# A change to a kernel

A Trainium2 kernel in Tile for eight cores. Each change is traced through the code before it is run; then its result is given, and at the end why.

## The inputs

From the reference program:

~~~python
D_MODEL = 1024
BATCH = 1
SEQ = 1024
DEPTH = 1
CTX_LEN = 256
GRID_W = 64
POOL_WIDTH = D_MODEL
POOL_GROUPS = 4
POOL_GROUP_DIM = POOL_WIDTH // POOL_GROUPS
POOL_WINDOWS = (2, 4, 8, 16)
N_HEADS = 16
QK_NOPE = 128
QK_ROPE = 64
V_DIM = 128
Q_LORA = 256
KV_LORA = 128
MLA_WIDTH = N_HEADS * V_DIM
ROPE_THETA = 10000.0
Q_BLOCK = 128
NORM_EPS = 1e-6
IN_SPLITS = (POOL_WIDTH, POOL_WIDTH, Q_LORA, KV_LORA + QK_ROPE, MLA_WIDTH, D_MODEL, D_MODEL)
IN_WIDTH = sum(IN_SPLITS)
kernel_name = "hybrid_pool_mla_prefix_dit_block"
_drawn_inputs = setup_float32
def setup_float32(seed: int = 0) -> dict:
    key = jax.random.key(0)
    ks = jax.random.split(key, 20)
    f32 = jnp.float32
    n = lambda k, shape, s: jax.random.normal(k, shape, f32) * s
    return {
        "x": n(ks[0], (BATCH, SEQ, D_MODEL), 1.0),
        "c": n(ks[1], (BATCH, D_MODEL), 1.0),
        "ctx": n(ks[2], (BATCH, CTX_LEN, D_MODEL), 1.0),
        "c_ctx": n(ks[3], (D_MODEL,), 1.0),
        "ada_w": n(ks[4], (DEPTH, D_MODEL, 3 * D_MODEL), D_MODEL ** -0.5),
        "ada_b": n(ks[5], (DEPTH, 3 * D_MODEL), 0.02),
        "norm_g": 1.0 + n(ks[6], (DEPTH, D_MODEL), 0.05),
        "w_in": n(ks[7], (DEPTH, D_MODEL, IN_WIDTH), D_MODEL ** -0.5),
        "b_gate": n(ks[8], (DEPTH, 2 * D_MODEL), 0.02),
        "w_pool": n(ks[9], (DEPTH, POOL_GROUPS, POOL_GROUP_DIM, POOL_GROUP_DIM), POOL_GROUP_DIM ** -0.5),
        "pool_scale": 1.0 + n(ks[10], (DEPTH, POOL_WIDTH), 0.1),
        "q_norm_g": 1.0 + n(ks[11], (DEPTH, Q_LORA), 0.05),
        "w_qb": n(ks[12], (DEPTH, Q_LORA, N_HEADS * (QK_NOPE + QK_ROPE)), Q_LORA ** -0.5),
        "kv_norm_g": 1.0 + n(ks[13], (DEPTH, KV_LORA), 0.05),
        "w_kvb": n(ks[14], (DEPTH, KV_LORA, N_HEADS * (QK_NOPE + V_DIM)), KV_LORA ** -0.5),
        "w_proj_pool": n(ks[15], (DEPTH, POOL_WIDTH, D_MODEL), POOL_WIDTH ** -0.5),
        "w_proj_mla": n(ks[16], (DEPTH, MLA_WIDTH, D_MODEL), MLA_WIDTH ** -0.5),
        "w_out": n(ks[17], (DEPTH, D_MODEL, D_MODEL), D_MODEL ** -0.5),
        "final_g": 1.0 + n(ks[18], (D_MODEL,), 0.05),
    }
def setup_float32(seed=0):
    import zlib
    import numpy as np
    out = dict(_drawn_inputs(seed))
    spreads = {}
    factors = {'ctx': 8.0,
     'ada_b': 4.093,
     'norm_g': 2.679,
     'b_gate': 8.0,
     'q_norm_g': 8.0,
     'kv_norm_g': 8.0}
    for name, (base, spread) in spreads.items():
        noise = np.random.default_rng([zlib.crc32(name.encode()), seed]).standard_normal(out[name].shape)
        drawn = base * np.exp(spread * noise) if base else spread * noise
        out[name] = __import__('jax').numpy.asarray(drawn.astype(out[name].dtype))
    for name, factor in factors.items():
        out[name] = (out[name] * factor).astype(out[name].dtype)
    return out
def setup_inputs():
    return {k: jnp.asarray(v).astype(jnp.bfloat16) for k, v in setup_float32(0).items()}
~~~

## The kernel

This version passes the check below. Parts that the changes do not touch are left out, as marked.

~~~python
import contextlib
import numpy as np
from concourse import mybir
import concourse.bass as bass
from concourse.libnrt import PhysicalAddress
from concourse.masks import make_identity
from concourse.replica_groups import get_dma_mask_from_physical, logical_to_physical_core_id
F32 = mybir.dt.float32
BF = mybir.dt.bfloat16
F16 = mybir.dt.float16
AF = mybir.ActivationFunctionType
ALU = mybir.AluOpType
AX = mybir.AxisListType
GROUPS = [list(range(8))]
SYNC = (mybir.DependencyClass.Sync, mybir.DependencyReason.DATA)
def input_shard_spec():
    cores = ("core_a", "core_b", "hbm")
    return {
        "ctx": (None, cores, None),
        "ada_w": (None, None, cores),
        "ada_b": (None, cores),
    }
def _tables():
    grid_w, half = 64, 32
    t_row = np.repeat(np.arange(16, dtype=np.float32), grid_w)
    t_col = np.tile(np.arange(grid_w, dtype=np.float32), 16)
# ... lines 27 to 31 left out
    tab = np.zeros((8, 128, 1040), np.float16)
# ... lines 33 to 55 left out
def kernel(tc, ins, outs):
    with contextlib.ExitStack() as es:
        E = mybir.EngineType
        es.enter_context(tc.manual_schedule(engines={E.PE, E.DVE, E.Activation, E.SP, E.Pool}))
        _body(tc, ins, outs, es)
def _body(tc, ins, outs, es):
# ... lines 62 to 64 left out
    w_in = ins["w_in"][0].rearrange("(k p) c -> p k c", p=128)
# ... lines 66 to 70 left out
    psr = es.enter_context(tc.psum_pool(name="psr", bufs=1))
    es0 = contextlib.ExitStack()
    ps0 = es0.enter_context(tc.psum_pool(name="ps0", bufs=5))
    def s_tile(shape, dt, name):
        return ps0.tile(shape, dt, name=name, tag="s")
    vec = sb.tile([16, 128], BF, name="vec")
    vec1 = sb.tile([11, 128], BF, name="vec1")
    vec2 = sb.tile([11, 128], BF, name="vec2")
    def rows(ap):
        return ap.rearrange("(k p) -> k p", p=128)
# ... lines 81 to 84 left out
    ada = wp.tile([128, 8, 384], BF, name="ada", tag="wch")
# ... lines 86 to 88 left out
    xh = sb.tile([48, 1024], BF, name="xh")
    pid = nc.sync.partition_id()
    xo = sb.tile([128, 1024], BF, name="xo")
# ... lines 92 to 96 left out
    wqkv = wp.tile([128, 8, 448], BF, name="wqkv", tag="wch")
    nc.sync.dma_start(out=wqkv[:, 0:4, :], in_=w_in[:, 0:4, 2048:2496])
    nc.sync.dma_start(out=wqkv[:, 4:6, :], in_=w_in[:, 4:6, 2048:2496])
    ones_b = sb.tile([128, 128], BF, name="ones_b")
    nc.vector.memset(ones_b[:], 1.0)
    def po_alloc(shape, dt, name):
        return psr.tile(shape, dt, name=name, tag="po")
    def sm_alloc(shape, dt, name):
        return psr.tile(shape, dt, name=name, tag="sm")
    def dummies(n):
        pdm = psr.tile([128, 128], F32, name="pdm", tag="f")
        for _ in range(n):
            nc.tensor.matmul(pdm[:], lhsT=ones_b[:], rhs=ones_b[:], start=True, stop=True, skip_group_check=True)
    dummies(26)
    idb = sb.tile([128, 128], BF, name="idb")
    make_identity(nc, idb[:])
    mhalf = sb.tile([128, 4], F32, name="mhalf")
    nc.gpsimd.memset(mhalf[:], -0.5)
    warm = sb.tile([128, 1], F32, name="warm")
    nc.scalar.activation(warm[:], mhalf[:, 0:1], AF.Tanh)
    idh = sb.tile([128, 128], F16, name="idh")
    nc.vector.tensor_copy(idh[:], idb[:])
    st = sb.tile([128, 8], F32, name="st")
    nc.vector.memset(st[:], 1.0)
    s3 = sb.tile([128, 4], F32, name="s3")
    nc.vector.memset(s3[:], 1.0)
    ones_h = sb.tile([128, 128], F16, name="ones_h")
# ... lines 124 to 127 left out
    qrp = sb.tile([128, 16, 128], F16, name="qrp")
    cka = sb.tile([128, 10, 129], F16, name="cka")
    nc.gpsimd.memset(qrp[:], 0.0)
    nc.gpsimd.memset(cka[:, :, 128:129], 1.0)
    krx = sb.tile([128, 8, 128], F16, name="krx")
    nc.vector.memset(krx[64:128], 0.0)
    def rsqrt(dst, src, eps=1e-6):
        nc.gpsimd.tensor_scalar(src, src, eps, None, ALU.add)
        nc.gpsimd.tensor_tensor(dst, src, mhalf[:, 0:1], ALU.pow)
    pv = s_tile([128, 16], BF, "pv")
    nc.tensor.transpose(pv[:], vec[:], idb[0:16, 0:16])
    vc = sb.tile([128, 16], F32, name="vc")
    nc.vector.tensor_copy(vc[:], pv[:])
    th = sb.tile([128, 16], F32, name="th")
    nc.scalar.activation(th[:], vc[:], AF.Tanh, scale=0.5)
    nc.vector.tensor_scalar(th[:], th[:], 0.5, 0.5, ALU.mult, ALU.add)
    sc = sb.tile([128, 2, 8], F16, name="sc")
# ... lines 145 to 148 left out
    vc1 = sb.tile([128, 11], F32, name="vc1")
# ... lines 150 to 157 left out
    adm = sb.tile([128, 3, 2], F32, name="adm")
    junk = sb.tile([128, 1024], BF, name="junk")
    junk2 = sb.tile([128, 1024], BF, name="junk2")
# ... lines 161 to 164 left out
    vc2 = sb.tile([128, 11], F32, name="vc2")
    ps_half = sb.tile([128, 8], F32, name="ps_half")
    nc.scalar.activation(junk[:, 512:1024], xo[:, 512:1024], AF.Square, scale=1.0 / 32, accum_out=st[:, 0:1])
    adg = sb.tile([128, 8, 6], F32, name="adg")
    with tc.collective(replica_groups=GROUPS, shared_outs=[adg[:]], sems=1) as cc:
# ... lines 170 to 177 left out
        nc.gpsimd.tensor_tensor(st[:, 3:4], st[:, 1:2], mhalf[:, 0:1], ALU.pow)
        cc.wait_inc(cc.sems[0], inc, acquire=[adg[:]])
    av = adg[:].rearrange("p r (i w) -> p (r i) w", w=2)
    dgh = sb.tile([48, 48], F16, name="dgh")
    dgx = sb.tile([128, 128], F16, name="dgx")
    nc.vector.tensor_scalar(dgx[:], idh[:], st[:, 2:3], None, ALU.mult)
    AB = sb.tile([128, 2, 8, 2], F32, name="AB")
# ... lines 185 to 193 left out
    def held(dma, src):
        tc.add_manual_dep(dma.ins, src.ins.name, mybir.DependencyInfo(*SYNC), reason="exchange goes first")
    held(nc.sync.dma_start(out=wqkv[:, 6:8, :], in_=w_in[:, 6:8, 2048:2496]), adm_i)
    tab = sb.tile([128, 1040], F16, name="tab")
    tab_src = d_tab[bass.ds(pid, 1)].rearrange("r p t -> (r p) t")
    nc.sync.dma_start(out=tab[:, 0:512], in_=tab_src[:, 0:512])
    wqbt, wkvt = [], []
    for g in range(4):
        t = sb.tile([128, 2, 768], BF, name=f"wqb{g}")
        wqbt.append(t)
        t = sb.tile([128, 1024], BF, name=f"wkv{g}")
        wkvt.append(t)
    def load_g0():
        nc.sync.dma_start(out=wqbt[0][:], in_=w_qb[:, :, 0:768])
        nc.sync.dma_start(out=wkvt[0][:], in_=ins["w_kvb"][0][:, 0:1024])
    def load_g(g, after=None):
        d1 = nc.sync.dma_start(out=wqbt[g][:], in_=w_qb[:, :, g * 768:(g + 1) * 768])
        d2 = nc.sync.dma_start(out=wkvt[g][:], in_=ins["w_kvb"][0][:, g * 1024:(g + 1) * 1024])
        if after is not None:
            held(d1, after)
    W = {}
    def load_w(nm, col, k0, dst=None, between=None):
        t = dst if dst is not None else wp.tile([128, 8, 512], BF, name="wch", tag="wch")
        src = ins[nm][0].rearrange("(k p) c -> p k c", p=128)[:, k0:k0 + 8, col:col + 512]
        for hh in range(2):
            nc.sync.dma_start(out=t[:, hh * 4:(hh + 1) * 4, :], in_=src[:, hh * 4:(hh + 1) * 4, :])
            if hh == 0 and between is not None:
                between()
        W[(nm, col, k0)] = t
    load_w("w_in", 2496, 0, between=load_g0)
    qan = sb.tile([128, 256], F16, name="qan")
    qaT = sb.tile([128, 2, 128], F16, name="qaT")
    qnT = sb.tile([128, 16, 128], F16, name="qnT", tag="A")
    qtT = sb.tile([128, 16, 128], F16, name="qtT")
    wkT = sb.tile([128, 16, 128], BF, name="wkT", tag="G")
    wqr = sb.tile([128, 2, 16, 64], BF, name="wqr", tag="B")
    qraw = sb.tile([128, 8, 128], F16, name="qraw", tag="D")
    rtmp = sb.tile([128, 8, 128], F16, name="rtmp", tag="E")
    ctmp = sb.tile([128, 8, 128], F16, name="ctmp", tag="F")
    bg = sb.tile([16, 128], BF, name="bg")
    bgT = sb.tile([128, 16], F32, name="bgT")
    rot_t = tab[:, 384:512]
    def q0(g, j0=0, j1=4):
        hs = slice(g * 4 + j0, g * 4 + j1)
        for k in range(2):
            nc.gpsimd.tensor_copy(wqr[:, k, hs], wqbt[g][:, k, j0 * 192:j1 * 192].rearrange("p (h c) -> p h c", c=192)[:, :, 128:192])
    def qA(g, alloc, copy, js=range(4)):
        n = len(js)
        pw = alloc([128, n, 128], BF, "pw")
        for i, j in enumerate(js):
            nc.tensor.transpose(pw[:, i, :], wkvt[g][:, j * 256:j * 256 + 128], idb[:])
        copy(wkT[:, g * 4 + js[0]:g * 4 + js[0] + n, :], pw[:])
    scratch, scratch_rd, deferred = [], [], []
    def qB(g, alloc, copy, js=range(4)):
        pn = alloc([128, len(js), 128], F32, "pn")
        for n, j in enumerate(js):
            for k in range(2):
                m = nc.tensor.matmul(pn[:, n, :], lhsT=wqbt[g][:, k, j * 192:j * 192 + 128], rhs=qaT[:, k, :],
                                 start=(k == 0), stop=(k == 1))
                scratch.append(m.ins)
        scratch_rd.append(copy(qnT[:, g * 4 + js[0]:g * 4 + js[-1] + 1, :], pn[:]))
    def qC(g, alloc, copy, js=range(2)):
        pr = alloc([128, len(js), 128], F32, "pr")
        for n, j in enumerate(js):
            for k in range(2):
                m = nc.tensor.matmul(pr[:, n, :], lhsT=wqr[:, k, g * 4 + 2 * j:g * 4 + 2 * j + 2, :].rearrange("p a c -> p (a c)"),
                                 rhs=qaT[:, k, :], start=(k == 0), stop=(k == 1))
                scratch.append(m.ins)
        scratch_rd.append(copy(qraw[:, g * 2 + js[0]:g * 2 + js[-1] + 1, :], pr[:]))
    def gscale(o, i):
        nc.scalar.activation(o, i, AF.Copy, scale=vc2[:, 2:3])
    def gscaled(o, i):
        deferred.append(lambda: gscale(o, i))
    def qD(g, alloc, copy, js=range(4)):
        pt = alloc([128, len(js), 128], F32, "pt")
        for n, j in enumerate(js):
            h = g * 4 + j
            nc.tensor.matmul(pt[:, n, :], lhsT=wkT[:, h, :], rhs=qnT[:, h, :], start=True, stop=True)
        copy(qtT[:, g * 4 + js[0]:g * 4 + js[-1] + 1, :], pt[:])
    def qE(g, alloc, act, js=range(2), defer=None):
        n = len(js)
        gs = slice(g * 2 + js[0], g * 2 + js[-1] + 1)
        prr = alloc([128, n, 128], F32, "prr")
        nc.tensor.matmul(prr[:], lhsT=rot_t, rhs=qraw[:, gs, :], start=True, stop=True)
        cosb = tab[:, 128:256].unsqueeze(1).to_broadcast([128, n, 128])
        sinb = tab[:, 256:384].unsqueeze(1).to_broadcast([128, n, 128])
        eng = nc.gpsimd if act else nc.vector
        eng.tensor_tensor(ctmp[:, gs, :], qraw[:, gs, :], cosb, ALU.mult)
        def fin_rope():
            if act:
                nc.scalar.copy(rtmp[:, gs, :], prr[:])
                eng.tensor_tensor(rtmp[:, gs, :], rtmp[:, gs, :], sinb, ALU.mult)
            else:
                eng.tensor_tensor(rtmp[:, gs, :], prr[:], sinb, ALU.mult)
            qv = qrp[:].rearrange("p (a two) t -> p a two t", two=2)
            eng.tensor_tensor(qv[0:64, gs, 0, :], ctmp[0:64, gs, :], rtmp[0:64, gs, :], ALU.add)
            eng.tensor_tensor(qv[0:64, gs, 1, :], ctmp[64:128, gs, :], rtmp[64:128, gs, :], ALU.add)
        if defer is None:
            fin_rope()
        else:
            defer.append(fin_rope)
    kx = sb.tile([128, 8, 128], F16, name="kx")
    kcr = sb.tile([128, 8, 64], F16, name="kcr")
    with tc.collective(replica_groups=GROUPS, shared_outs=[krx[:], kx[:], kcr[:], cka[:]], sems=4) as cc:
        gh = sb.tile([128, 8], F16, name="gh")
        nc.gpsimd.tensor_scalar(gh[:], av[:, 16:24, 0], 0.5, None, ALU.mult)
        hx = sb.tile([128, 8, 176], F16, name="hx")
        tmpc = sb.tile([128, 8, 48], F32, name="tmpc")
        pay = sb.tile([128, 256], F16, name="pay")
        payc = sb.tile([32, 256], F16, name="payc")
        nc.vector.tensor_scalar(dgh[:], idh[0:48, 0:48], st[0:48, 3:4], None, ALU.mult)
        pxh = s_tile([128, 8, 48], F32, "pxh")
        for k in range(8):
            nc.tensor.matmul(pxh[:, k, :], lhsT=xh[:, k * 128:(k + 1) * 128], rhs=dgh[:], start=True, stop=True)
        for k in range(4):
            nc.vector.tensor_scalar(hx[:, k, 8:136], pxo[k], AB[:, 0, k, 0:1], AB[:, 1, k, 0:1], ALU.mult, ALU.add)
        nc.vector.tensor_tensor(tmpc[:, :, 0:32], pxh[:, :, 0:32], AB[:, 0, :, 1:2].to_broadcast([128, 8, 32]), ALU.mult)
        nc.vector.tensor_tensor(hx[:, :, 144:176], tmpc[:, :, 0:32], AB[:, 1, :, 1:2].to_broadcast([128, 8, 32]), ALU.add)
        for k in range(4, 8):
            nc.scalar.activation(hx[:, k, 8:136], pxo[k], AF.Identity, bias=AB[:, 1, k, 0:1], scale=AB[:, 0, k, 0:1])
        pq = s_tile([128, 192], F32, "pq")
        pqq = s_tile([128, 256], F32, "pqq")
        pc = s_tile([32, 192], F32, "pc")
        order = (0, 4, 1, 5, 2, 6, 3, 7)
        for n, k in enumerate(order):
            nc.tensor.matmul(pq[:], lhsT=hx[:, k, 8:136], rhs=wqkv[:, k, 256:448], start=(n == 0), stop=(n == 7))
            nc.tensor.matmul(pqq[:], lhsT=hx[:, k, 8:136], rhs=wqkv[:, k, 0:256], start=(n == 0), stop=(n == 7))
        for kc in range(8):
            nc.tensor.matmul(pc[:], lhsT=hx[:, kc, 144:176], rhs=wqkv[:, kc, 256:448], start=(kc == 0), stop=(kc == 7))
        g0 = psr.tile([128, 4, 128], F32, name="pg", tag="f")
        g0_todo = [(k, j) for k in range(8) for j in range(4)]
        def gate0(n):
            for k, j in g0_todo[:n]:
                nc.tensor.matmul(g0[:, j, :], lhsT=W[("w_in", 2496, 0)][:, k, j * 128:(j + 1) * 128], rhs=hx[:, k, 8:136],
                                 start=(k == 0 and j == 0), stop=(k == 7), skip_group_check=True)
            del g0_todo[:n]
        r3 = sb.tile([128, 3], F32, name="r3")
        def addeps(n, p=128):
            nc.vector.tensor_scalar(s3[0:p, n:n + 1], s3[0:p, n:n + 1], 1e-6, None, ALU.add)
        def powr(n, p=128):
            nc.gpsimd.tensor_tensor(r3[0:p, n:n + 1], s3[0:p, n:n + 1], mhalf[0:p, 0:1], ALU.pow)
        nc.vector.memset(pay[:, 192:256], 0.0)
        nc.vector.memset(payc[:, 192:256], 0.0)
        nc.scalar.activation(junk[:, 0:128], pq[:, 0:128], AF.Square, scale=128 ** -0.5, accum_out=s3[:, 0:1])
        nc.scalar.activation(junk[:, 0:256], pqq[:], AF.Square, scale=1.0 / 16, accum_out=s3[:, 2:3])
        t1 = sb.tile([128, 64], F32, name="t1")
        t2 = sb.tile([128, 64], F32, name="t2")
        kv4 = pq[:, 128:192].rearrange("p (s h j) -> p s h j", s=2, h=2)
        sn4 = tab[:, 64:128].rearrange("p (s h j) -> p s h j", s=2, h=2)
        t24 = t2[:].rearrange("p (s h j) -> p s h j", s=2, h=2)
        nc.vector.tensor_tensor(t1[:], pq[:, 128:192], tab[:, 0:64], ALU.mult)
        addeps(0)
        powr(0)
# ... lines 347 to 349 left out
        powr(2)
        nc.vector.tensor_tensor(pay[:, 128:192], t1[:], t2[:], ALU.add)
        nc.scalar.copy(pay[:, 0:128], pq[:, 0:128])
        nc.scalar.copy(qan[:], pqq[:])
        nc.scalar.activation(junk[0:32, 0:128], pc[:, 0:128], AF.Square, scale=128 ** -0.5, accum_out=s3[0:32, 1:2])
        ppr = s_tile([128, 128], F32, "ppr")
        gate0(4)
        nc.tensor.matmul(ppr[:], lhsT=pay[:, 128:256], rhs=idh[:], start=True, stop=True)
        gate0(4)
        mineR = sb.tile([64, 128], F16, name="mineR")
        nc.scalar.copy(mineR[:], ppr[0:64, :])
        inc0 = cc.remote_dma_broadcast_einops(krx[0:64], mineR[:], remote_sem=cc.sems[0], repeat="R p f -> S p R f")
        dgk = sb.tile([128, 128], F16, name="dgk")
        nc.vector.tensor_scalar(dgk[:], idh[:], r3[:, 0:1], None, ALU.mult)
        addeps(1, 32)
        powr(1, 32)
        q0(0)
        ppt = s_tile([128, 128], F32, "ppt")
        nc.tensor.matmul(ppt[:], lhsT=pay[:, 0:128], rhs=dgk[:], start=True, stop=True)
        dgq = sb.tile([128, 128], F16, name="dgq")
        nc.scalar.activation(dgq[:], idh[:], AF.Copy, scale=r3[:, 2:3])
        nc.scalar.copy(payc[:, 0:192], pc[:])
        mineL = sb.tile([128, 128], F16, name="mineL")
        nc.vector.tensor_copy(mineL[:], ppt[:])
        payN = sb.tile([128, 128], F16, name="payN")
        nc.vector.tensor_scalar(payN[:], pay[:, 0:128], r3[:, 0:1], None, ALU.mult)
        inc1 = cc.remote_dma_broadcast_einops(kx[:], mineL[:], remote_sem=cc.sems[1], repeat="R p f -> S p R f")
        gate0(8)
        pqa = s_tile([128, 2, 128], F32, "pqa")
        for j in range(2):
            nc.tensor.matmul(pqa[:, j, :], lhsT=qan[:, j * 128:(j + 1) * 128], rhs=dgq[:], start=True, stop=True)
        dgc = sb.tile([32, 32], F16, name="dgc")
        nc.vector.tensor_scalar(dgc[:], idh[0:32, 0:32], r3[0:32, 1:2], None, ALU.mult)
        nc.vector.tensor_tensor(qaT[:], pqa[:], vc2[:, 0:2].unsqueeze(2).to_broadcast([128, 2, 128]), ALU.mult)
        ppc = s_tile([128, 64], F32, "ppc")
        nc.tensor.matmul(ppc[:, 32:64], lhsT=payc[:, 128:256], rhs=idh[0:32, 0:32], start=True, stop=True)
        nc.tensor.matmul(ppc[:, 0:32], lhsT=payc[:, 0:128], rhs=dgc[:], start=True, stop=True)
        mineC = sb.tile([128, 64], F16, name="mineC")
        mineC_i = nc.scalar.copy(mineC[:], ppc[:])
        pgt = po_alloc([8, 128], F16, "pgt")
        nc.tensor.transpose(pgt[:], gh[:], idh[:])
        gr = sb.tile([8, 128], F16, name="gr")
        nc.scalar.copy(gr[:], pgt[:])
        qA(0, sm_alloc, nc.vector.tensor_copy)
        nc.vector.tensor_tensor(tmpc[:, :, 32:48], pxh[:, :, 32:48], AB[:, 0, :, 0:1].to_broadcast([128, 8, 16]), ALU.mult)
        inc2 = cc.remote_dma_broadcast_einops(kcr[:], mineC[:], remote_sem=cc.sems[2], repeat="R p f -> S p R f")
        inc3 = cc.remote_dma_broadcast_einops(cka[:, 0:8, 0:128], payN[:], remote_sem=cc.sems[3], repeat="R p f -> S p R f")
        qB(0, s_tile, nc.scalar.copy, (0, 1))
        qC(0, s_tile, nc.vector.tensor_copy, (0,))
        gate0(2)
        qD(0, s_tile, gscale, (0, 1))
        qE(0, s_tile, False, (0,))
        nc.vector.tensor_scalar(ps_half[:], vc2[:, 3:11], 0.5, None, ALU.mult)
        qB(0, po_alloc, nc.scalar.copy, (2, 3))
        qC(0, sm_alloc, nc.vector.tensor_copy, (1,))
        load_g(1, mineC_i)
        q0(1)
        cc.wait_inc(cc.sems[0], inc0, acquire=[krx[:]])
        cc.wait_inc(cc.sems[1], inc1, acquire=[kx[:]])
        cc.wait_inc(cc.sems[2], inc2, acquire=[kcr[:]])
        cc.wait_inc(cc.sems[3], inc3, acquire=[cka[:, 0:8, 0:128]])
    nc.sync.dma_start(out=tab[:, 512:1040], in_=tab_src[:, 512:1040])
    nc.sync.dma_start(out=bg[:], in_=ins["b_gate"].rearrange("a (k p) -> (a k) p", p=128))
    mb = tab[:, 1024:1040].unsqueeze(1).to_broadcast([128, 8, 16])
    nc.gpsimd.tensor_tensor(tmpc[:, :, 32:48], tmpc[:, :, 32:48], AB[:, 1, :, 0:1].to_broadcast([128, 8, 16]), ALU.add)
    nc.gpsimd.tensor_tensor(hx[:, :, 0:8], tmpc[:, :, 32:40], mb[:, :, 0:8], ALU.mult)
    nc.gpsimd.tensor_tensor(hx[:, :, 136:144], tmpc[:, :, 40:48], mb[:, :, 8:16], ALU.mult)
    load_w("w_in", 3008, 0)
    load_w("w_in", 0, 0)
    load_g(2)
    load_w("w_in", 512, 0)
    load_w("w_in", 3520, 0)
    load_g(3)
    dram = es.enter_context(tc.tile_pool(name="dram", bufs=1, space=bass.MemoryType.DRAM))
    gd = dram.tile([8, 128], F16, name="gd")
    nc.sync.dma_start(out=gd[:], in_=gr[:])
    load_w("w_in", 1024, 0)
    wpool = sb.tile([128, 4, 2, 256], BF, name="wpool")
    nc.sync.dma_start(out=wpool[:], in_=ins["w_pool"][0].rearrange("g (k p) d -> p g k d", p=128))
    load_w("w_in", 1536, 0)
    load_w("w_in", 4032, 0)
    load_w("w_in", 4544, 0)
    fgb = sb.tile([128, 1024], BF, name="fgb")
    nc.sync.dma_start(out=fgb[:], in_=ins["final_g"].rearrange("(a d) -> a d", a=1).to_broadcast([128, 1024]))
    gbc = sb.tile([128, 1024], F16, name="gbc")
    nc.sync.dma_start(out=gbc[:], in_=gd[:].rearrange("r p -> (r p)").unsqueeze(0).to_broadcast([128, 1024]))
    wo = [sb.tile([128, 8, 512], BF, name=f"wo{i}") for i in range(2)]
    load_w("w_out", 0, 0, dst=wo[0])
    load_w("w_in", 5056, 0)
    load_w("w_in", 5568, 0)
    load_w("w_out", 512, 0, dst=wo[1])
    load_w("w_in", 6080, 0)
    for i in range(2):
        load_w("w_proj_pool", 512 * i, 0)
    for k0 in range(2):
        for i in range(2):
            load_w("w_proj_mla", 512 * i, 8 * k0)
    kcx = sb.tile([128, 2, 2, 128], F16, name="kcx")
    for a in range(2):
        nc.scalar.copy(kcx[:, a].rearrange("p b t -> p (b t)").rearrange("p (r t) -> p r t", t=32),
                       kcr[:, :, a * 32:(a + 1) * 32])
    def key(a, kt):
        return (kx, krx)[a][:, kt, :] if kt < 8 else kcx[:, a, kt - 8, :]
    es0.close()
    psS = es.enter_context(tc.psum_pool(name="psS", bufs=1, reuse_waits="tile"))
    S = psS.tile([128, 2, 10, 128], F32, name="S")
    Sbank = S[:].rearrange("p a k q -> p (a k q)")
    zT = sb.tile([128, 16, 128], BF, name="zT")
    gm2 = sb.tile([128, 16, 128], BF, name="gm2")
    gp2 = sb.tile([128, 8, 128], BF, name="gp2")
    H = {}
    s0_ins, s1_ins = [], []
    def scores(h, after4=None, kts=None):
        for kt in kts or (range(10) if h % 2 == 0 else (2, 3, 4, 5, 6, 7, 8, 9, 0, 1)):
            shared = (kt >= 8) if h % 2 == 0 else (kt < 2)
            if after4 is not None and kt == (5, 7)[h % 2]:
                after4()
            for a, q in enumerate((qtT, qrp)):
                m = nc.tensor.matmul(S[:, h % 2, kt, :], lhsT=key(a, kt), rhs=q[:, h, :], start=(a == 0), stop=(a == 1), skip_group_check=True)
                if h == 0:
                    s0_ins.append(m.ins)
                else:
                    if kts:
                        s1_ins.append(m.ins)
                    for n in (("dsub1",) if shared else ("dmax", "dsub0", "dsub1")):
                        if n in H[h - 1]:
                            tc.declare_no_dep(m.ins, H[h - 1][n].ins, reason="other banks")
    def d_max(h):
        mx = at.tile([128, 128], BF, name="mx", tag="mx")
        d = nc.vector.tensor_reduce(mx[:], S[:, h % 2].rearrange("p k q -> p q k"), axis=AX.X, op=ALU.max)
        H[h] = dict(mx=mx, dmax=d)
        return d
    def p_maxT(h):
        pm = psr.tile([128, 128], BF, name="pm", tag="sm")
        nc.tensor.transpose(pm[:], H[h]["mx"][:], idb[:])
        H[h]["pm"] = pm
    def d_maxT(h):
        pm = H[h]["pm"]
        nm = at.tile([128, 1], BF, name="nm", tag="nm")
        nc.vector.reduce_max(nm[:], pm[:], axis=AX.X)
        H[h]["nm"] = nm
    def p_bcast(h):
        pb = psr.tile([128, 128], F32, name="pb", tag="sm")
        nc.tensor.matmul(pb[:], lhsT=H[h]["nm"][:].to_broadcast([128, 128]), rhs=idb[:], start=True, stop=True)
        mbc = at.tile([128, 128], F32, name="mbc", tag="mbc")
        nc.scalar.copy(mbc[:], pb[:])
        H[h]["pb"] = mbc
    def d_sub(h):
        sx = at.tile([128, 10, 128], F32, name="sx", tag="sx")
        parts = (slice(8, 10), slice(0, 8)) if h % 2 == 0 else (slice(0, 2), slice(2, 10))
        for n, b in enumerate(parts):
            nb = b.stop - b.start
            d = nc.vector.tensor_tensor(sx[:, b, :], S[:, h % 2, b, :], H[h]["pb"][:].unsqueeze(1).to_broadcast([128, nb, 128]), ALU.subtract)
            H[h][f"dsub{n}"] = d
            if h == 15:
                for m in pm_ins:
                    tc.declare_no_dep(d.ins, m.ins, reason="other banks")
            if h == 0:
                for m in s1_ins + scratch + [r.ins for r in scratch_rd]:
                    tc.declare_no_dep(d.ins, m, reason="other banks")
        H[h]["sx"] = sx
    def a_exp(h):
        P = at.tile([128, 10, 128], BF, name="P", tag="P")
        nc.scalar.activation(P[:], H[h]["sx"][:], AF.Exp, scale=192 ** -0.5)
        H[h]["P"] = P
    def p_pv(h, mid=None, at_kt=0):
        po = psr.tile([128, 129], F32, name="po", tag="po")
        for kt in range(10):
            if mid is not None and kt == at_kt:
                mid()
            nc.tensor.matmul(po[:], lhsT=H[h]["P"][:, kt, :], rhs=cka[:, kt, :], start=(kt == 0), stop=(kt == 9))
        H[h]["po"] = po
    def d_rcp(h):
        ri = at.tile([128, 1], F32, name="ri", tag="ri")
        nc.vector.reciprocal(ri[:], H[h]["po"][:, 128:129])
        H[h]["ri"] = ri
    def a_oc(h):
        ri = H[h]["ri"]
        oc = at.tile([128, 128], F16, name="oc", tag="oc")
        nc.scalar.activation(oc[:], H[h]["po"][:, 0:128], AF.Copy, scale=ri[:])
        H[h]["oc"] = oc
    def p_oT(h):
        poT = psr.tile([128, 128], F16, name="poT", tag="po")
        nc.tensor.transpose(poT[:], H[h]["oc"][:], idh[:])
        H[h]["poT"] = poT
    def a_oT(h):
        poT = H[h]["poT"]
        ocT = at.tile([128, 128], F16, name="ocT", tag="ocT")
        gscale(ocT[:], poT[:])
        H[h]["ocT"] = ocT
    def p_wv(h):
        pz = psr.tile([128, 128], F32, name="pz", tag="po")
        g, j = h // 4, h % 4
        nc.tensor.matmul(pz[:], lhsT=wkvt[g][:, j * 256 + 128:j * 256 + 256], rhs=H[h]["ocT"][:], start=True, stop=True)
        H[h]["pz"] = pz
    def d_z(h):
        nc.vector.scalar_tensor_tensor(zT[:, h, :], H[h]["pz"][:], 0.5, gm2[:, h, :], ALU.mult, ALU.mult)
    def f_alloc(shape, dt, name):
        return psr.tile(shape, dt, name=name, tag="f")
    def gate_evac(p, dst, a, n):
        tg = at.tile([128, 4, 128], F16, name="tg", tag="tg")
        xg = at.tile([128, 4, 128], F16, name="xg", tag="xg")
        nc.scalar.activation(tg[:, 0:n], p, AF.Tanh, scale=0.5)
        nc.scalar.copy(xg[:, 0:n], p)
        nc.gpsimd.tensor_tensor(tg[:, 0:n], tg[:, 0:n], xg[:, 0:n], ALU.mult)
        if dst is gp2:
            nc.gpsimd.tensor_tensor(tg[:, 0:n], tg[:, 0:n], xg[:, 0:n], ALU.add)
            nc.gpsimd.tensor_tensor(dst[:, a:a + n, :], tg[:, 0:n],
                                    ps_half[:, a:a + n].unsqueeze(2).to_broadcast([128, n, 128]), ALU.mult)
        else:
            nc.gpsimd.tensor_tensor(dst[:, a:a + n, :], tg[:, 0:n], xg[:, 0:n], ALU.add)
    def f_gate(dst, base, g, part=None, kouter=False, js=range(4)):
        w = W[("w_in", base, 0)]
        box = {} if part is None else {"p": part}
        def mm(j, k):
            def go():
                if not box:
                    box["p"] = f_alloc([128, 4, 128], F32, "pg")
                nc.tensor.matmul(box["p"][:, j, :], lhsT=w[:, k, j * 128:(j + 1) * 128], rhs=hx[:, k, 8:136],
                                 start=(k == 0 and (j == 0 or not kouter)), stop=(k == 7), skip_group_check=kouter)
            return go
        def evac():
            gate_evac(box["p"][:, js[0]:js[-1] + 1, :], dst, g * 4 + js[0], len(js))
        if part is not None:
            return [], evac
        if kouter:
            return [mm(j, k) for k in range(8) for j in range(4)], evac
        return [mm(j, k) for j in js for k in range(8)], evac
    uT = sb.tile([128, 8, 144], F32, name="uT")
    dT = sb.tile([128, 8, 128], F16, name="dT")
    zpT = sb.tile([128, 8, 128], BF, name="zpT")
    def pool_part(g):
        src = uT[:, 2 * g:2 * g + 2, :]
        width = 144
        for lv in range(g + 1):
            step = 1 << lv
            dst = a1.tile([128, 2, 144], F32, name=f"pl{lv % 2}", tag=f"pl{lv % 2}")
            width -= step
            nc.gpsimd.tensor_tensor(dst[:, :, 0:width], src[:, :, 0:width], src[:, :, step:step + width], ALU.add)
            src = dst
        o = 8 - (1 << g)
        m = a1.tile([128, 2, 128], F32, name="plm", tag="plm")
        cb = tab[:, 512 + g * 128:640 + g * 128].unsqueeze(1).to_broadcast([128, 2, 128])
        nc.gpsimd.tensor_tensor(m[:], src[:, :, o:o + 128], cb, ALU.mult)
        nc.gpsimd.tensor_tensor(dT[:, 2 * g:2 * g + 2, :], m[:], uT[:, 2 * g:2 * g + 2, 8:136], ALU.subtract)
    def f_u(tiles, extra=None):
        box = {}
        def alloc():
            if not box:
                t = f_alloc([128, 512], F32, "pu")
                box["p"] = t[:, 0:len(tiles) * 144].rearrange("p (n t) -> p n t", t=144)
                box["g"] = t[:, 384:512]
        def mm(n, ct, k):
            def go():
                alloc()
                w = W[("w_in", 512 * (ct // 4), 0)]
                c0 = (ct % 4) * 128
                nc.tensor.matmul(box["p"][:, n, :], lhsT=w[:, k, c0:c0 + 128], rhs=hx[:, k, 0:144],
                                 start=(k == 0), stop=(k == 7))
            return go
        def mmg(k):
            def go():
                alloc()
                dst, base, g, j = extra
                nc.tensor.matmul(box["g"], lhsT=W[("w_in", base, 0)][:, k, j * 128:(j + 1) * 128], rhs=hx[:, k, 8:136],
                                 start=(k == 0), stop=(k == 7))
            return go
        def evac():
            nc.scalar.copy(uT[:, tiles[0]:tiles[-1] + 1, :], box["p"])
            if extra is not None:
                dst, base, g, j = extra
                gate_evac(box["g"].unsqueeze(1), dst, g * 4 + j, 1)
            for g in range(4):
                if 2 * g + 1 in tiles:
                    pool_part(g)
        mms = [mm(n, ct, k) for n, ct in enumerate(tiles) for k in range(8)]
        return mms + ([mmg(k) for k in range(8)] if extra is not None else []), evac
    def f_pool(hf):
        box = {}
        def mm(j, k):
            def go():
                if not box:
                    box["p"] = psr.tile([128, 4, 128], F32, name="pp", tag="sm")
                g, e = (hf * 4 + j) // 2, j % 2
                nc.tensor.matmul(box["p"][:, j, :], lhsT=wpool[:, g, k, e * 128:(e + 1) * 128], rhs=dT[:, 2 * g + k, :],
                                 start=(k == 0), stop=(k == 1))
            return go
        def evac():
            tp = a1.tile([128, 4, 128], F32, name="tp", tag="tp")
            nc.scalar.copy(tp[:], box["p"][:])
            for e in range(0, 4, 2):
                a = hf * 4 + e
                nc.gpsimd.tensor_tensor(zpT[:, a:a + 2, :], tp[:, e:e + 2, :], gp2[:, a:a + 2, :], ALU.mult)
        return [mm(j, k) for j in range(4) for k in range(2)], evac
    late = {}
    def lazy(name, shape, dt, tag):
        if name not in late:
            late[name] = sb.tile(shape, dt, name=name, tag=tag)
        return late[name]
    def f_m(i):
        w = W[("w_in", 4544 + 512 * i, 0)]
        box = {}
        def mm(j, k):
            def go():
                if not box:
                    box["p"] = f_alloc([128, 4, 128], F32, "pmg")
                nc.tensor.matmul(box["p"][:, j, :], lhsT=w[:, k, j * 128:(j + 1) * 128], rhs=hx[:, k, 8:136], start=(k == 0), stop=(k == 7))
            return go
        def evac():
            thm = lazy("thm", [128, 4, 512], F16, "A")
            for j in range(4):
                nc.scalar.activation(thm[:, i, j * 128:(j + 1) * 128], box["p"][:, j, :], AF.Tanh, scale=0.5, bias=bgT[:, i * 4 + j:i * 4 + j + 1])
        return [mm(j, k) for j in range(4) for k in range(8)], evac
    def f_pp(i, kouter=False):
        w = W[("w_proj_pool", 512 * i, 0)]
        box = {}
        def mm(j, k):
            def go():
                if not box:
                    box["p"] = f_alloc([128, 4, 128], F32, "py")
                nc.tensor.matmul(box["p"][:, j, :], lhsT=w[:, k, j * 128:(j + 1) * 128], rhs=zpT[:, k, :],
                                 start=(k == 0 and (j == 0 or not kouter)), stop=(k == 7), skip_group_check=kouter)
            return go
        def evac():
            mgp = lazy("mgp", [128, 2, 512], BF, "B")
            yp = a1.tile([128, 512], F32, name="yp", tag="tp")
            yt = a1.tile([128, 512], F32, name="yt", tag="yt")
            nc.scalar.copy(yp[:], box["p"][:].rearrange("p a t -> p (a t)"))
            nc.gpsimd.tensor_tensor(yt[:], late["thm"][:, i, :], yp[:], ALU.mult)
            nc.gpsimd.tensor_tensor(mgp[:, i, :], yt[:], yp[:], ALU.add)
        return [mm(j, k) for k in range(8) for j in range(4)] if kouter else [mm(j, k) for j in range(4) for k in range(8)], evac
    def CPd(o, i):
        deferred.append(lambda: nc.scalar.copy(o, i))
    def qp(fn, g, alloc=sm_alloc):
        return [lambda: fn(g, alloc, gscaled if fn is qD else CPd)], None
    def qe(g, alloc=sm_alloc):
        return [lambda: qE(g, alloc, True, defer=deferred)], None
    def q2(f1, f2):
        def go():
            t = sm_alloc([128, 4, 128], F32, "ec")
            f1(lambda shape, dt, name: t[:, 0:2].bitcast(BF).rearrange("p a (b t) -> p (a b) t", t=128) if dt == BF else t[:, 0:2])
            f2(lambda *a: t[:, 2:4])
        return [go], None
    CP = nc.scalar.copy
    fillers = {
        0: [f_gate(gm2, 2496, 0, g0)],
        1: [f_gate(gm2, 3008, 1, None, True), qe(1, po_alloc)],
        2: [f_u([0, 1, 2]), qp(qA, 1)],
        3: [f_u([3, 4, 5]), qp(qD, 1)],
        4: [f_u([6, 7], (gm2, 3520, 2, 0)), q2(lambda al: qA(2, al, CPd), lambda al: qC(2, al, CPd))],
        5: [f_gate(gm2, 3520, 2, js=(1, 2, 3)), qp(qB, 2)],
        6: [f_gate(gp2, 1024, 0), q2(lambda al: qA(3, al, CPd), lambda al: qE(2, al, True, defer=deferred))],
        7: [f_gate(gp2, 1536, 1), qp(qD, 2)],
        8: [f_gate(gm2, 4032, 3), qp(qB, 3)],
        9: [f_m(0), qp(qD, 3)],
        10: [f_m(1), qp(qC, 3)],
        11: [f_m(2), qe(3)],
        12: [f_m(3), f_pool(0)],
        13: [f_pp(0, True), f_pool(1)],
        14: [f_pp(1)],
    }
    def fgroup(s, i):
        fs = fillers.get(s, [])
        if i == 0:
            return fs[0] if fs else ([], None)
        return [f for x in fs[1:] for f in x[0]], [x[1] for x in fs[1:] if x[1] is not None]
    pm_ins = []
    def pm_mm(hs, js=range(8)):
        for h in hs:
            for j in js:
                w = W[("w_proj_mla", 512 * (j // 4), 8 * (h // 8))]
                m = nc.tensor.matmul(Sbank[:, j * 128:(j + 1) * 128], lhsT=w[:, h % 8, (j % 4) * 128:(j % 4 + 1) * 128],
                                     rhs=zT[:, h, :], start=(h == 0 and j % 4 == 0), stop=(h == 15), skip_group_check=True)
                pm_ins.append(m)
                for d in ("dmax", "dsub0", "dsub1"):
                    if d in H.get(15, {}):
                        tc.declare_no_dep(m.ins, H[15][d].ins, reason="other banks")
    def ctx_rows(alloc):
        pk = alloc([128, 2, 128], F16, "pk")
        for j in range(2):
            nc.tensor.transpose(pk[:, j, :], key(0, 8 + j), idh[:])
        nc.scalar.copy(cka[:, 8:10, 0:128], pk[:])
    def s_scratch(b):
        return lambda shape, dt, name: Sbank[:, b * 512:b * 512 + shape[1] * 128].rearrange("p (j t) -> p j t", t=128)
    scores(0)
    dm0 = d_max(0)
    qE(0, po_alloc, True, (1,))
    qD(0, sm_alloc, gscale, (2, 3))
    gate0(6)
    del scratch[:], scratch_rd[:]
    qB(1, s_scratch(3), CP)
    qC(1, s_scratch(4), CP)
    rb, rc = (r.ins for r in scratch_rd)
    for m in scratch:
        tc.declare_no_dep(m, dm0.ins, reason="other banks")
    for r in (rb, rc):
        for m in s0_ins + [dm0.ins]:
            tc.declare_no_dep(r, m, reason="other banks")
    for m in scratch[8:]:
        tc.declare_no_dep(rb, m, reason="other banks")
        tc.declare_no_dep(m, rb, reason="other banks")
    for m in scratch[:8]:
        tc.declare_no_dep(rc, m, reason="other banks")
    gate0(3)
    p_maxT(0)
    d_maxT(0)
    gate0(len(g0_todo))
    pbg = psr.tile([128, 16], BF, name="pbg", tag="po")
    nc.tensor.transpose(pbg[:], bg[:], idb[0:16, 0:16])
    nc.vector.tensor_scalar(bgT[:], pbg[:], 0.5, None, ALU.mult)
    p_bcast(0)
    fillers[0][0][1]()
    scores(1, None, (2, 3, 4, 5, 6, 7, 8, 9))
    ctx_rows(sm_alloc)
    d_sub(0)
    pieces = [(0, 512), (512, 768), (768, 1024)]
    py2 = [None] * 3
    def residual(n):
        c0, c1 = pieces[n]
        py2[n] = psr.tile([128, c1 - c0], F32, name="pw2", tag=("f", "sm", "po")[n])
        nc.tensor.matmul(py2[n][:], lhsT=idb[:], rhs=xo[:, c0:c1], start=True, stop=False)
    pend = None
    for s in range(1, 16):
        mm0, ev0 = fgroup(s, 0)
        mm1, ev1 = fgroup(s, 1)
        def early():
            if s >= 2:
                for f in mm1:
                    f()
                p_oT(s - 2)
                a_oT(s - 2)
        if s == 3:
            q0(2)
        if pend is not None:
            pend()
        scores(s, early, (0, 1) if s == 1 else None)
        if s == 1:
            for f in mm0[:8]:
                f()
            del mm0[:8]
            for f in mm1:
                f()
            a_exp(0)
        for f in deferred + ev1:
            f()
        del deferred[:]
        if s > 1:
            a_exp(s - 1)
# ... lines 798 to 821 left out
        if s == 15:
            pm_mm((2,), range(6, 8))
        p_pv(s - 1, lambda: p_bcast(s), 6 if nb > na else 8)
        d_rcp(s - 1)
        if 1 <= s:
# ... lines 827 to 838 left out
        if s in (9, 11, 13, 15):
            n = (9, 11, 13, 15).index(s)
            i, kk = n // 2, (n % 2) * 4
            nc.gpsimd.tensor_tensor(wo[i][:, kk:kk + 4, :], wo[i][:, kk:kk + 4, :],
                                    gbc[:, i * 512:(i + 1) * 512].unsqueeze(1).to_broadcast([128, 4, 512]), ALU.mult)
        pend = ev0
    fall = [wp.tile([128, 8, 512], BF, name="fall", tag="wch") for _ in range(2)]
# ... lines 846 to 865 left out
    mgT = sb.tile([128, 8, 128], BF, name="mgT", tag="E")
    mgf = mgT[:].rearrange("p a t -> p (a t)")
    thm, mgp = late["thm"], late["mgp"]
    sf = sb.tile([128, 5], F32, name="sf")
    reads = []
    def merge(q):
        sl = slice((q % 2) * 256, (q % 2) * 256 + 256)
        tm = at.tile([128, 256], BF, name="tm", tag="tm")
        reads.append(nc.vector.scalar_tensor_tensor(tm[:], thm[:, 2 + q // 2, sl], 1.0, Sbank[:, q * 256:(q + 1) * 256], ALU.add, ALU.mult))
        nc.vector.tensor_tensor(mgf[:, q * 256:(q + 1) * 256], tm[:], mgp[:, q // 2, sl], ALU.add)
    pm_mm((15,), range(4))
    merge(0)
# ... lines 878 to 885 left out
    def wo_mm(n, ks):
        c0, c1 = pieces[n]
        for k in ks:
            nc.tensor.matmul(py2[n][:], lhsT=mgT[:, k, :], rhs=wo[c0 // 512][:, k, c0 % 512:c0 % 512 + c1 - c0], start=False, stop=(k == 7))
    for n in range(3):
        wo_mm(n, (0, 1))
# ... lines 892 to 894 left out
    yf = sb.tile([128, 1024], F32, name="yf")
    fin = sb.tile([128, 1024], BF, name="fin", tag="F")
    for n, (c0, c1) in enumerate(pieces):
        nc.scalar.activation(junk[:, c0:c1], py2[n][:], AF.Square, scale=1.0 / 32, accum_out=sf[:, n:n + 1])
        if n == 1:
            nc.vector.scalar_tensor_tensor(sf[:, 3:4], sf[:, 0:1], 1e-6, sf[:, 1:2], ALU.add, ALU.add)
        if n == 2:
            nc.vector.tensor_tensor(sf[:, 2:3], sf[:, 2:3], sf[:, 3:4], ALU.add)
        nc.vector.tensor_tensor(yf[:, c0:c1], py2[n][:], fgb[:, c0:c1], ALU.mult)
    nc.gpsimd.tensor_tensor(sf[:, 4:5], sf[:, 2:3], mhalf[:, 0:1], ALU.pow)
# ... lines 905 to 907 left out
    def land(rank, n):
        c0, c1 = cols[n]
        return one[:, c0:c1] if rank == 1 else dst[n][:, rank, :]
    def parcel(rank, n):
        return next(i for i, (rs, ns) in enumerate(parcels) if rank in rs and n in ns)
    with tc.collective(replica_groups=GROUPS, shared_outs=[f[:] for f in fall], sems=7) as cc:
        for n, (c0, c1) in enumerate(cols):
            if n % 2 == 0:
                nc.vector.tensor_scalar(fin[:, c0:c1], yf[:, c0:c1], sf[:, 4:5], None, ALU.mult)
            else:
                nc.scalar.activation(fin[:, c0:c1], yf[:, c0:c1], AF.Copy, scale=sf[:, 4:5])
        for arm in tc.SwitchCoreId([mybir.EngineType.Pool], n=128):
            rank = arm.logical % 8
# ... lines 921 to 924 left out
            if rank:
                for n, (c0, c1) in enumerate(cols):
                    cc.remote_dma(land(rank, n), fin[:, c0:c1], remote_sem=cc.sems[parcel(rank, n)],
                                  pid=to.pnc, routing_id=to.rid, dma_engine_mask=masks[rank])
            else:
                cc.wait_entry_barrier(synchronizes=[f[:] for f in fall])
                for i, (rs, ns) in enumerate(parcels):
                    cc.wait_inc(cc.sems[i], len(ns) * sum(bin(masks[r]).count("1") for r in rs),
                                acquire=[land(r, n) for n in ns for r in rs])
    ov = out[0].rearrange("(r p) d -> p r d", p=128)
    def store(r0, r1, n, c0, c1):
        nc.sync.dma_start(out=ov[:, r0:r1, n * 512 + c0:n * 512 + c1], in_=fall[n][:, r0:r1, c0:c1])
# ... lines 937 to 948 left out
~~~

## The check

Each version is built for the chip and then run in the instruction-level simulator with its race detector on. The run must end, and the outputs must be finite and agree with the reference within bounds. A version can fail by a data race, a semaphore race, a deadlock, NaN or inf, wrong values, a read of memory that it has not written, or a refusal by the build. The simulator fills memory that was never written with NaN and refuses most reads of bytes that still belong to an earlier tile. Tile gives a tile its slot at its first write; tiles of one tag take their slots in the order in which the code first writes them, while other ready work may be reordered; a deadlock over slots is found when the kernel is built.

## Change 1, to the kernel above

~~~diff
--- before.py
+++ after.py
@@ -386,19 +386,20 @@
         nc.tensor.matmul(ppc[:, 0:32], lhsT=payc[:, 0:128], rhs=dgc[:], start=True, stop=True)
         mineC = sb.tile([128, 64], F16, name="mineC")
         mineC_i = nc.scalar.copy(mineC[:], ppc[:])
+        qA(0, sm_alloc, nc.vector.tensor_copy)
+        inc2 = cc.remote_dma_broadcast_einops(kcr[:], mineC[:], remote_sem=cc.sems[2], repeat="R p f -> S p R f")
+        inc3 = cc.remote_dma_broadcast_einops(cka[:, 0:8, 0:128], payN[:], remote_sem=cc.sems[3], repeat="R p f -> S p R f")
+        qB(0, s_tile, nc.scalar.copy, (0, 1))
+        qC(0, s_tile, nc.vector.tensor_copy, (0,))
         pgt = po_alloc([8, 128], F16, "pgt")
         nc.tensor.transpose(pgt[:], gh[:], idh[:])
         gr = sb.tile([8, 128], F16, name="gr")
         nc.scalar.copy(gr[:], pgt[:])
-        qA(0, sm_alloc, nc.vector.tensor_copy)
+        gate0(4)
+        qD(0, s_tile, gscale, (0,))
+        qD(0, s_tile, gscale, (1,))
+        qE(0, s_tile, False, (0,))
         nc.vector.tensor_tensor(tmpc[:, :, 32:48], pxh[:, :, 32:48], AB[:, 0, :, 0:1].to_broadcast([128, 8, 16]), ALU.mult)
-        inc2 = cc.remote_dma_broadcast_einops(kcr[:], mineC[:], remote_sem=cc.sems[2], repeat="R p f -> S p R f")
-        inc3 = cc.remote_dma_broadcast_einops(cka[:, 0:8, 0:128], payN[:], remote_sem=cc.sems[3], repeat="R p f -> S p R f")
-        qB(0, s_tile, nc.scalar.copy, (0, 1))
-        qC(0, s_tile, nc.vector.tensor_copy, (0,))
-        gate0(2)
-        qD(0, s_tile, gscale, (0, 1))
-        qE(0, s_tile, False, (0,))
         nc.vector.tensor_scalar(ps_half[:], vc2[:, 3:11], 0.5, None, ALU.mult)
         qB(0, po_alloc, nc.scalar.copy, (2, 3))
         qC(0, sm_alloc, nc.vector.tensor_copy, (1,))
@@ -408,13 +409,13 @@
         cc.wait_inc(cc.sems[1], inc1, acquire=[kx[:]])
         cc.wait_inc(cc.sems[2], inc2, acquire=[kcr[:]])
         cc.wait_inc(cc.sems[3], inc3, acquire=[cka[:, 0:8, 0:128]])
-    nc.sync.dma_start(out=tab[:, 512:1040], in_=tab_src[:, 512:1040])
-    nc.sync.dma_start(out=bg[:], in_=ins["b_gate"].rearrange("a (k p) -> (a k) p", p=128))
     mb = tab[:, 1024:1040].unsqueeze(1).to_broadcast([128, 8, 16])
     nc.gpsimd.tensor_tensor(tmpc[:, :, 32:48], tmpc[:, :, 32:48], AB[:, 1, :, 0:1].to_broadcast([128, 8, 16]), ALU.add)
     nc.gpsimd.tensor_tensor(hx[:, :, 0:8], tmpc[:, :, 32:40], mb[:, :, 0:8], ALU.mult)
     nc.gpsimd.tensor_tensor(hx[:, :, 136:144], tmpc[:, :, 40:48], mb[:, :, 8:16], ALU.mult)
     load_w("w_in", 3008, 0)
+    nc.sync.dma_start(out=tab[:, 512:1040], in_=tab_src[:, 512:1040])
+    nc.sync.dma_start(out=bg[:], in_=ins["b_gate"].rearrange("a (k p) -> (a k) p", p=128))
     load_w("w_in", 0, 0)
     load_g(2)
     load_w("w_in", 512, 0)
@@ -690,11 +691,15 @@
             f1(lambda shape, dt, name: t[:, 0:2].bitcast(BF).rearrange("p a (b t) -> p (a b) t", t=128) if dt == BF else t[:, 0:2])
             f2(lambda *a: t[:, 2:4])
         return [go], None
+    def gate_bias(al):
+        pbg = al()[:, 0, :].bitcast(BF)[:, 0:16]
+        nc.tensor.transpose(pbg, bg[:], idb[0:16, 0:16])
+        deferred.append(lambda: nc.scalar.activation(bgT[:], pbg, AF.Copy, scale=0.5))
     CP = nc.scalar.copy
     fillers = {
         0: [f_gate(gm2, 2496, 0, g0)],
         1: [f_gate(gm2, 3008, 1, None, True), qe(1, po_alloc)],
-        2: [f_u([0, 1, 2]), qp(qA, 1)],
+        2: [f_u([0, 1, 2]), q2(lambda al: qA(1, al, CPd), gate_bias)],
         3: [f_u([3, 4, 5]), qp(qD, 1)],
         4: [f_u([6, 7], (gm2, 3520, 2, 0)), q2(lambda al: qA(2, al, CPd), lambda al: qC(2, al, CPd))],
         5: [f_gate(gm2, 3520, 2, js=(1, 2, 3)), qp(qB, 2)],
@@ -750,13 +755,9 @@
         tc.declare_no_dep(m, rb, reason="other banks")
     for m in scratch[:8]:
         tc.declare_no_dep(rc, m, reason="other banks")
-    gate0(3)
     p_maxT(0)
     d_maxT(0)
     gate0(len(g0_todo))
-    pbg = psr.tile([128, 16], BF, name="pbg", tag="po")
-    nc.tensor.transpose(pbg[:], bg[:], idb[0:16, 0:16])
-    nc.vector.tensor_scalar(bgT[:], pbg[:], 0.5, None, ALU.mult)
     p_bcast(0)
     fillers[0][0][1]()
     scores(1, None, (2, 3, 4, 5, 6, 7, 8, 9))
~~~

### Trace

1. Inventory, in diff order.
- Hunk 1: moves `pgt`/`gr` (tag "po", one bank) behind `qC(0, ..., (0,))`. It moves the `inc2`/`inc3` sends up, turns `gate0(2)` into `gate0(4)`, and splits `qD(0, ..., (0, 1))` into two `s_tile` calls. The DVE read of `pxh` into `tmpc[:, :, 32:48]` moves behind `qE`.
- Hunk 2: the SP loads of `tab[:, 512:1040]` and `bg` move from before the three `hx`-halo Pool instructions to after `load_w("w_in", 3008, 0)`.
- Hunk 3: adds `gate_bias`, using half of the `ec` tile (tag "sm"), `bg`, `bgT` and `deferred`.
- Hunk 4: filler 2 becomes `q2(qA(1), gate_bias)`.
- Hunk 5: removes `gate0(3)` and the `pbg` transpose and evacuation (tag "po").

2. Gate counts. `g0_todo` has 8*4 = 32 entries. Before: 4+4+8+2+6+3 = 27, and the last call takes 5. After: 4+4+8+4+6 = 26, and the last call takes 6. All 32 run before `fillers[0][0][1]()` evacuates `g0`. The only start is at (0,0), still first in its bank, and no other tile shares tag "f" meanwhile. The count closes.

3. Tag "po". Does the moved `pgt` collide with `qB(0, po_alloc, ...)`? The order is `pgt` transpose, `nc.scalar.copy(gr[:], pgt[:])`, then `pn` from `po_alloc`. The ACT read precedes that write in the code and the release of `pgt` depends only on it. `gh` was written by Pool at the top of the collective. `gr` is read later by the `gd` DMA. No cycle.

4. Tag "s", 5 slots. `pxh` now lives through `pn`, `pr`, `pt`, `pt`, `prr`. Is there a slot cycle? Even in the passing code, `ppt`, the fifth allocation after `pxh`, precedes `pxh`'s last read on DVE, and `mineL` on DVE reads `ppt` ahead of that read. A strict rotation would therefore already be a cycle, so slots come from whichever is released. After the change, holding `pxh` leaves four. `pq`, `pqq`, `pc`, `ppr`, `ppt`, `pqa` and `ppc` all have their readers earlier in code. `pn`, `pr`, `pt(0)`, `pt(1)` take four. `prr` needs a fifth, and `pn` is released by `scratch_rd.append(copy(qnT...))` on ACT, before `gscale`. That copy waits on `pn`'s matmuls alone, so the slot frees without anything behind `prr`. No deadlock is shown.

5. Split `qD`. With `js=(0,)`, `pt` is [128,1,128] and the destination is `qtT[:, 0:1, :]`; with `(1,)` it is `qtT[:, 1:2, :]`. Inputs `wkT[:, 0:4]` come from `qA(0)` and `qnT[:, 0:2]` from `qB(0, ..., (0, 1))`. `qE(0, ..., (0,))` reads `qraw[:, 0:1]`, written by `qC`. Each output is one ACT read of fp32 PSUM. Legal and written.

6. Sends. `inc2` reads `mineC` after `mineC_i`; `inc3` reads `payN`, written by DVE beforehand. Order `inc0..inc3` and semaphores 0 to 3 are unchanged, as are the four `wait_inc` lines. Nothing on the semaphores changes in meaning.

7. `gate_bias`. `q2` passes `lambda *a: t[:, 2:4]`, so `al()` is [128,2,128] F32. `[:, 0, :].bitcast(BF)` is 256 columns, and `[:, 0:16]` gives a [128,16] BF output, same dtype as `bg`. Sixteen elements are even in count and start 1024 bytes into the bank, on a word. The Trainium skill's PSUM page says a 2-byte transpose clears the bank's bits, not its data. The first half holds `qA(1)` transposes, which do not accumulate, so nothing is lost. The ACT evacuation goes through `deferred` and runs in the same trip s=2. `bgT` is first read in `f_m(0)`, at s=9. `bg` is loaded from SP long before in code. Closed.

8. Removed `pbg`. Its tag-"po" tile goes with its only writer and reader; nobody else names it. The `scratch` lists are untouched: 8 matmuls of `qB(1)`, then 4 of `qC(1)`. `p_maxT(0)` uses "sm". Closed.

9. The tab load. Who writes `tab[:, 1024:1040]` before its first read? Code order after the change:
`mb = tab[:, 1024:1040].unsqueeze(1).to_broadcast([128, 8, 16])`
`nc.gpsimd.tensor_tensor(hx[:, :, 0:8], tmpc[:, :, 32:40], mb[:, :, 0:8], ALU.mult)`
`nc.gpsimd.tensor_tensor(hx[:, :, 136:144], tmpc[:, :, 40:48], mb[:, :, 8:16], ALU.mult)`
`load_w("w_in", 3008, 0)`
`nc.sync.dma_start(out=tab[:, 512:1040], in_=tab_src[:, 512:1040])`
The only earlier load is `nc.sync.dma_start(out=tab[:, 0:512], in_=tab_src[:, 0:512])`. It covers columns 0 to 511, bytes 0 to 1023 of a 2080-byte row. The read is at columns 1024 to 1039, bytes 2048 to 2079. No printed line between writes there.

10. Could the DMA still get in first in time? Dependencies are drawn from the access history in code order. The Pool reads are traced first, so the DMA becomes a write after a read and must wait for both Pool instructions. The late position is enforced, not just possible. Left-out lines 347 to 349 sit in the middle of the norm work and cannot be read; `tab_src` gives no sign of a further load there.

11. Consequence. The first product, `hx[:, k, 0:8]`, multiplies `tmpc` by unwritten fp16, on all 128 partitions and on every core. The memory holds the NaN fill. Columns 0:8 and 136:144 feed `f_u` through `rhs=hx[:, k, 0:144]`, then `uT`, `pool_part` and the output. The other users of the late part, `tab[:, 512 + g * 128:...]` in `pool_part`, are traced after the DMA and are sound. The defect is confined to the mask columns.

12. Forecast. Slots, gate counts, semaphores and the new bias path close. The mask read in step 9 precedes its only writer on every schedule, so it is certain, and no earlier fault was found. It is met at the first Pool multiply by `mb`, as a read of never-written bytes; NaN in later tensors would be its follow-on.

Verdict before the run: it reads memory that it has not written, or goes out of bounds (chance of passing: 3 in 100).

### Result

The version read memory that it had not written, or went out of bounds.

~~~text
concourse.bass_interp.WorkerFailure: Worker process crashed during simulation: 1 (exit code 1), 3 (exit code 1), 4 (exit code 1), 5 (exit code 1), 6 (exit code 1), 7 (exit code 1), 8 (exit code 1)
Worker 1 raised RuntimeError: Attempt to read data for sbuf tensor tab_298 (id: 37) accessed memory that's uninitialized
(The other workers' errors are in this exception's `raised`, and on stderr.)
~~~

## Trying a fix

Step 9 found this fault. The message's `tab_298` is the tile `tab`; the uninitialized bytes are columns 1024 to 1039, which the two Pool multiplies by `mb` read before the load of `tab[:, 512:1040]`. Worker 1 is one of seven listed workers that met it.

~~~diff
--- before.py
+++ after.py
@@ -410,4 +410,5 @@
         cc.wait_inc(cc.sems[2], inc2, acquire=[kcr[:]])
         cc.wait_inc(cc.sems[3], inc3, acquire=[cka[:, 0:8, 0:128]])
+    nc.sync.dma_start(out=tab[:, 512:1040], in_=tab_src[:, 512:1040])
     mb = tab[:, 1024:1040].unsqueeze(1).to_broadcast([128, 8, 16])
     nc.gpsimd.tensor_tensor(tmpc[:, :, 32:48], tmpc[:, :, 32:48], AB[:, 1, :, 0:1].to_broadcast([128, 8, 16]), ALU.add)
@@ -415,5 +416,4 @@
     nc.gpsimd.tensor_tensor(hx[:, :, 136:144], tmpc[:, :, 40:48], mb[:, :, 8:16], ALU.mult)
     load_w("w_in", 3008, 0)
-    nc.sync.dma_start(out=tab[:, 512:1040], in_=tab_src[:, 512:1040])
     nc.sync.dma_start(out=bg[:], in_=ins["b_gate"].rearrange("a (k p) -> (a k) p", p=128))
     load_w("w_in", 0, 0)
~~~

The load of `tab[:, 512:1040]` again precedes both reads through `mb`, so they wait for written data. The `bg` load stays late, ahead of its transpose in `gate_bias`. The patch adds no tile and changes no count. What remains at risk is a second fault hidden by the first: the shared bank of `qA(1)` and `gate_bias`. Chance of passing: 86 in 100.

The patched version passed the check.

The pass confirms that loading `tab[:, 512:1040]` ahead of the reads cures the fault; the patched version was not run on a chip. It gives up the late place of that load, while `bg` stays late. Placing the three Pool lines after the late load would have kept both late. "one of seven listed workers that met it" claims too much: seven workers crashed, but the printed error is worker 1's alone.

## Why change 1 failed

The deciding rule is that a write must be traced before the read that needs it: dependencies are recorded in code order, so a load traced after its reader gives that reader no wait. The rule comes from the code and from that recording. Before the change, the load stood ahead of the multiplies.

A chip would be harmed too (not run): the multiplies would use leftover SBUF bytes as the mask, and the halo columns of `hx` feed `f_u`.

The trace in hindsight. The forecast was right, by the right cause. Steps 9 and 10 decided it.

Step 1 numbers five hunks where the diff has four: `gate_bias` and the new filler 2 stand in one hunk.

Step 7 is false at "`bgT` is first read in `f_m(0)`, at s=9": that evacuation is `ev0`, kept by `pend = ev0` and called in trip s=10. The write in trip s=2 still comes first.

Step 4 (slots of tag "s") rests partly on left-out lines, since the home of `pxo` is not printed. Step 10 sets lines 347 to 349 aside on a guess, which the message bears out. The slot doubt was settled when change 1 was built; the pass of the patched version settles in the simulator the `gate_bias` doubt, as it keeps that part of the change.

To carry over. When a load is moved later in code order, list every reader that needs the data it brings, including views such as `mb`, and check that each still stands after the load; a reader left ahead of it gets no wait and makes the load wait instead.
